# A change to a kernel

A Trainium2 kernel in Tile. Each change is traced through the code before it is run; then its result is given, and at the end why.

## The inputs

From the reference program:

~~~python
D_MODEL = 1024
BATCH = 1
SEQ = 1024
DEPTH = 1
D_RNN = D_MODEL
RNN_HEADS = 8
RNN_BLOCK = D_RNN // RNN_HEADS
RNN_CONV = 4
RG_C = 8.0
ATT_HEADS = 8
HEAD_DIM = 128
ATT_WIDTH = ATT_HEADS * HEAD_DIM
Q_BLOCK = 128
D_FF = 3 * D_MODEL
FFN_CONV = 3
EPS = 1e-6
IN_SPLITS = (D_RNN, D_RNN, ATT_WIDTH, ATT_WIDTH, ATT_WIDTH, D_MODEL, D_MODEL)
D_IN = sum(IN_SPLITS)
kernel_name = "hybrid_rglru_stickbreak_adaln_convffn"
_drawn_inputs = setup_inputs
def setup_inputs(seed: int = 0) -> dict:
    key = jax.random.key(seed)
    ks = jax.random.split(key, 24)
    n = jax.random.normal
    L, D = DEPTH, D_MODEL
    u = jax.random.uniform(ks[10], (L, D_RNN), minval=0.9, maxval=0.999)
    a0 = u ** (1.0 / RG_C)
    lam = jnp.log(a0) - jnp.log1p(-a0)
    return {
        "x": n(ks[0], (BATCH, SEQ, D), jnp.float32),
        "c": n(ks[1], (BATCH, D), jnp.float32),
        "ada_w": n(ks[2], (L, D, 6 * D), jnp.float32) * (0.5 * D ** -0.5),
        "ada_b": n(ks[3], (L, 6 * D), jnp.float32) * 0.01,
        "norm1_g": 1.0 + 0.05 * n(ks[4], (L, D), jnp.float32),
        "w_in": n(ks[5], (L, D, D_IN), jnp.float32) * D ** -0.5,
        "conv_w": n(ks[6], (L, RNN_CONV, D_RNN), jnp.float32) * RNN_CONV ** -0.5,
        "conv_b": n(ks[7], (L, D_RNN), jnp.float32) * 0.01,
        "rg_wa": n(ks[8], (L, RNN_HEADS, RNN_BLOCK, RNN_BLOCK), jnp.float32) * RNN_BLOCK ** -0.5,
        "rg_ba": n(ks[9], (L, D_RNN), jnp.float32) * 0.01,
        "rg_wx": n(ks[11], (L, RNN_HEADS, RNN_BLOCK, RNN_BLOCK), jnp.float32) * RNN_BLOCK ** -0.5,
        "rg_bx": n(ks[12], (L, D_RNN), jnp.float32) * 0.01,
        "rg_lambda": lam.astype(jnp.float32),
        "q_norm_g": 1.0 + 0.05 * n(ks[13], (L, HEAD_DIM), jnp.float32),
        "k_norm_g": 1.0 + 0.05 * n(ks[14], (L, HEAD_DIM), jnp.float32),
        "w_out": n(ks[15], (L, D, D), jnp.float32) * D ** -0.5,
        "norm2_g": 1.0 + 0.05 * n(ks[16], (L, D), jnp.float32),
        "ffn_up": n(ks[17], (L, D, 2 * D_FF), jnp.float32) * D ** -0.5,
        "ffn_conv_w": n(ks[18], (L, FFN_CONV, 2 * D_FF), jnp.float32) * FFN_CONV ** -0.5,
        "ffn_conv_b": n(ks[19], (L, 2 * D_FF), jnp.float32) * 0.01,
        "ffn_down": n(ks[20], (L, D_FF, D), jnp.float32) * D_FF ** -0.5,
    }
def setup_inputs(seed=0):
    import zlib
    import numpy as np
    out = dict(_drawn_inputs(seed))
    spreads = {}
    factors = {'ada_b': 2.856,
     'conv_b': 5.451,
     'rg_ba': 64.0,
     'rg_bx': 25.317,
     'q_norm_g': 8.0,
     'k_norm_g': 8.0,
     'ffn_conv_b': 8.0}
    for name, (base, spread) in spreads.items():
        noise = np.random.default_rng([zlib.crc32(name.encode()), seed]).standard_normal(out[name].shape)
        drawn = base * np.exp(spread * noise) if base else spread * noise
        out[name] = __import__('jax').numpy.asarray(drawn.astype(out[name].dtype))
    for name, factor in factors.items():
        out[name] = (out[name] * factor).astype(out[name].dtype)
    return out
~~~

## The kernel

This version passes the check below. Parts that the changes do not touch are left out, as marked.

~~~python
import math
from contextlib import ExitStack
import concourse.bass as bass
import concourse.tile as tile
from concourse import mybir
from concourse._compat import with_exitstack
from concourse.masks import make_identity
F32 = mybir.dt.float32
F32R = mybir.dt.float32r
I32 = mybir.dt.int32
BF16 = mybir.dt.bfloat16
AF = mybir.ActivationFunctionType
ALU = mybir.AluOpType
P = 128
S = 1024
D = 1024
NB = D // P
H2 = 512
HEADS = 8
DFF = 3072
NF = DFF // P
NK = NF // 2
EPS = 1e-6
RG_C = 8.0
COLS = [("g1", 8), ("cb", 8), ("ba", 8), ("bx", 8), ("lam", 8), ("g2", 8), ("gq", 1), ("gk", 1), ("cw", 32),
        ("ab", 48), ("fb", 48), ("fw", 144)]
BUFS = {"raw": 2, "wh": 4, "wl": 4, "pre": 4, "beta": 3, "sg": 4}
WHOLE = (5, 7)
AHEAD = 2000
@with_exitstack
def trunk(ctx, tc, x, x_t, c, cols, ada_t, w_in, rg_w, w_out, ffn_up, ffn_down, out):
    nc = tc.nc
    out = out[0]
    mm = nc.tensor.matmul
    act = nc.scalar.activation
    tt = nc.vector.tensor_tensor
    stt = nc.vector.scalar_tensor_tensor
    tsc = nc.vector.tensor_scalar
    cst = ctx.enter_context(tc.tile_pool(name="cst", bufs=1))
    A = ctx.enter_context(tc.tile_pool(name="A", bufs=32))
    B = ctx.enter_context(tc.tile_pool(name="B", bufs=8))
    W = ctx.enter_context(tc.tile_pool(name="W", bufs=2))
    def atile(name):
        return A.tile([P, H2], F32R, tag="a", name=name)
    def btile(name):
        return B.tile([P, S], F32, tag="b", name=name)
    def lo_of(out_, full, hi_):
        return tt(out=out_, in0=full, in1=hi_.bitcast(F32), op=ALU.subtract)
    ident = cst.tile([P, P], F32, name="ident")
    make_identity(nc, ident)
    sel = W.tile([P, 4, P], F32, tag="raw", name="sel").rearrange("p k m -> p (k m)")[:, :256].rearrange("p (a b) -> p a b", a=16)
# ... lines 52 to 54 left out
    selr = cst.tile([P, 16, 16], F32R, name="selr")
    nc.vector.tensor_copy(selr, sel)
    par = cst.tile([P, sum(k for _, k in COLS)], F32, name="par")
    nc.sync.dma_start(par, cols)
    mod = cst.tile([P, 48], F32, name="mod")
# ... lines 60 to 63 left out
    def col(name, j=0, k=1):
        return par[:, first[name] + j:first[name] + j + k]
    one = ExitStack()
    pp = one.enter_context(tc.tile_pool(name="m1p", bufs=1, space=bass.MemoryType.PSUM))
    cb = one.enter_context(tc.tile_pool(name="cb", bufs=1)).tile([P, D], F32, name="cb")
    gqs = cst.tile([P, 1], F32, name="gqs")
    def rsqrt(pool, src, p, n, scale, name):
        size = max(n, P) if pool is m1 else n
        m, r, t = (pool.tile([P, size], F32, tag=f"rs_{k}", name=f"{name}{k}", bufs=1)[:p, :n] for k in "mrt")
        y = pool.tile([P, size], I32, tag="rs_y", name=name + "y", bufs=1)[:p, :n]
        tsc(out=m, in0=src, scalar1=scale, scalar2=EPS, op0=ALU.mult, op1=ALU.add)
        tsc(out=y, in0=m.bitcast(I32), scalar1=1, scalar2=None, op0=ALU.logical_shift_right)
        tsc(out=y, in0=y, scalar1=-1.0, scalar2=float(0x5F3759DF), op0=ALU.mult, op1=ALU.add)
        cur = y.bitcast(F32)
        for _ in range(3):
            stt(out=t, in0=cur, scalar=-0.5, in1=cur, op0=ALU.mult, op1=ALU.mult)
            tt(out=t, in0=t, in1=m, op=ALU.mult)
            stt(out=r, in0=t, scalar=1.5, in1=cur, op0=ALU.add, op1=ALU.mult)
            cur = r
        return r
    hi = [[None, None] for _ in range(NB)]
    lo = [[None, None] for _ in range(NB)]
    s1 = cst.tile([P, NB], F32, name="s1")
    s2 = cst.tile([P, NB], F32, name="s2")
    sp8 = cst.tile([P, NB], F32, name="sp8")
    nsp8 = cst.tile([P, NB], F32, name="nsp8")
    m1 = one.enter_context(tc.tile_pool(name="m1", bufs=1))
    def wsplit(w, j, n, name, ahead=AHEAD, lo_eng=None):
        kk = 4 // n
        parts = []
        with tc.high_priority(offset=ahead):
            for i in range(NB // kk):
                raw = W.tile([P, kk, n * P], F32, tag="raw", name=f"{name}r{i}", bufs=2)
                for b in range(n):
                    nc.sync.dma_start(raw[:, :, b * P:(b + 1) * P], w[j + b, :, kk * i:kk * i + kk, :])
                wh = W.tile([P, kk, n * P], F32R, tag="wh", name=f"{name}h{i}", bufs=4)
                wl = W.tile([P, kk, n * P], F32R, tag="wl", name=f"{name}l{i}", bufs=4)
                nc.scalar.copy(wh, raw)
                (lo_eng or nc.vector).tensor_tensor(out=wl, in0=raw, in1=wh.bitcast(F32), op=ALU.subtract)
                parts.append((wh, wl))
        return parts
    def dot(t, n):
        stt(out=t, in0=t, scalar=1.0, in1=cb, op0=ALU.mult, op1=ALU.mult, accum_out=mod[:, n:n + 1])
    def modulate(t, n):
        dot(t, n)
        tt(out=mod[:, n:n + 1], in0=mod[:, n:n + 1], in1=col("ab", n), op=ALU.add)
    def halves(t, hf):
        return t[:, hf * H2:(hf + 1) * H2]
    def gemm(acc, parts, hi, lo, hfs, ks=range(NB)):
        for k in ks:
            wh, wl = parts[k // 4]
            for i, (w, r) in enumerate(((wh, hi), (wh, lo), (wl, hi))):
                for hf in hfs:
                    mm(acc[hf], w[:, k % 4], r[k][hf], start=(k == 0 and i == 0), stop=(k == NB - 1 and i == 2))
    ab1 = cst.tile([P, NB], F32, name="ab1")
    nc.vector.tensor_scalar_add(ab1, col("ab", 8, 8), 1.0)
    ada_rows = ada_t.rearrange("(n p) k -> n p k", p=P)
    def load_modulation(j):
        if j % 4 < 2:
            both = m1.tile([P, 2, D], F32, tag=("vh", "vl")[j % 4], name=f"ada{j}")
            sc, sh = both[:, 0], both[:, 1]
        else:
            sc, sh = (m1.tile([P, D], F32, tag=tag, name=f"ada{n}", bufs=2) for tag, n in (("al", 8 + j), ("ah", j)))
        nc.sync.dma_start(sc, ada_rows[8 + j])
        nc.sync.dma_start(sh, ada_rows[j])
        return sc, sh
    def scale_shift(j, sc, sh):
        dot(sc, 8 + j)
        dot(sh, j)
        stt(out=s1[:, j:j + 1], in0=mod[:, 8 + j:9 + j], scalar=ab1[:, j:j + 1], in1=col("g1", j),
            op0=ALU.add, op1=ALU.mult)
        tt(out=mod[:, j:j + 1], in0=mod[:, j:j + 1], in1=col("ab", j), op=ALU.add)
    def first_load(comp, rtag):
        raws = []
        for i in range(2):
            raw = (W if rtag == "raw" else m1).tile([P, 4, P], F32, tag=rtag, name=f"w{comp}_0r{i}", bufs=BUFS[rtag])
            nc.sync.dma_start(raw, w_in[comp * NB, :, 4 * i:4 * i + 4, :])
            raws.append(raw)
        return raws
    def first_split(comp, raws, htag, ltag):
        parts = []
        for i, raw in enumerate(raws):
            wh = (W if htag == "wh" else m1).tile([P, 4, P], F32R, tag=htag, name=f"w{comp}_0h{i}", bufs=BUFS[htag])
            wl = (W if ltag == "wl" else m1).tile([P, 4, P], F32R, tag=ltag, name=f"w{comp}_0l{i}", bufs=BUFS[ltag])
            nc.scalar.copy(wh, raw)
            parts.append((wh, wl))
        return parts
    def first_rest(comp, raws):
        for (wh, wl), raw in zip(first_w[comp], raws):
            lo_of(wl, raw, wh)
    ss = cst.tile([P, NB], F32, name="ss")
    FIRST = ((3, "acc"), (2, "z"), (6, "tp"))
    with tc.manual_schedule():
# ... lines 157 to 168 left out
        def squares(t):
            junk = m1.tile([P, D], F32, tag="y", name=f"junk1_{t}", bufs=2)
            act(junk, xr[t], AF.Square, accum_out=ss[:, t:t + 1])
        def weights(comp, htag, ltag):
            first_w[comp] = first_split(comp, raws[comp], htag, ltag)
            first_rest(comp, raws[comp])
        def norm(on_act):
            r = rsqrt(m1, ss, P, NB, 1.0 / D, "r1")
            for t in range(NB):
                if t in on_act:
                    act(xr[t], xr[t], AF.Identity, scale=r[:, t:t + 1])
                else:
                    tsc(out=xr[t], in0=xr[t], scalar1=r[:, t:t + 1], scalar2=None, op0=ALU.mult)
        def channels(n):
            j, hf = units[n]
            px = pp.tile([P, H2], F32, tag=("st", "py")[n % 2], name=f"px{j}_{hf}", bufs=1)
            for u in range(4):
                nc.tensor.transpose(px[:, u * P:(u + 1) * P], xr[4 * hf + u][:, j * P:(j + 1) * P], ident)
            hi[j][hf] = atile(f"hh{j}_{hf}")
            hn[n] = m1.tile([P, H2], F32, tag="prr", name=f"hn{j}_{hf}", bufs=4)
            for dst in (hi[j][hf], hn[n]):
                act(dst, px, AF.Identity, bias=mod[:, j:j + 1], scale=s1[:, j:j + 1])
        def rest(n):
            j, hf = units[n]
            lo[j][hf] = atile(f"hl{j}_{hf}")
            lo_of(lo[j][hf], hn.pop(n), hi[j][hf])
        units = [(j, hf) for j in range(NB) for hf in range(2)]
        first_acc = {comp: [pp.tile([P, H2], F32, tag=tag, name=f"acc{comp}_0_{hf}", bufs=2) for hf in range(2)]
# ... lines 197 to 207 left out
        for hf in range(2):
# ... lines 209 to 211 left out
        for n, (j, hf) in enumerate(units):
# ... lines 213 to 222 left out
    tu = cst.tile([P, NB], F32, name="tu")
    ts_ = cst.tile([P, NB], F32, name="ts_")
    tz = cst.tile([P, NB], F32, name="tz")
    act(tu, lam, AF.Abs)
    act(tu, tu, AF.Exp, scale=-1.0)
    nc.vector.tensor_scalar_add(ts_, tu, 2.0)
    nc.vector.reciprocal(ts_, ts_)
    tt(out=ts_, in0=ts_, in1=tu, op=ALU.mult)
    tt(out=tz, in0=ts_, in1=ts_, op=ALU.mult)
    nc.vector.memset(tu, 1.0 / 17)
    for m in (15, 13, 11, 9, 7, 5, 3, 1):
        tt(out=tu, in0=tu, in1=tz, op=ALU.mult)
        nc.vector.tensor_scalar_add(tu, tu, 1.0 / m)
    tt(out=tu, in0=tu, in1=ts_, op=ALU.mult)
    tsc(out=tz, in0=lam, scalar1=-1.0, scalar2=0.0, op0=ALU.mult, op1=ALU.max)
# ... lines 238 to 241 left out
    mix = []
    dram = ctx.enter_context(tc.tile_pool(name="dr", bufs=1, space=bass.MemoryType.DRAM))
    ybd = dram.tile([HEADS, P, S], F32, name="ybd")
    gts = dram.tile([2, D], F32, name="gts")
    rkd = dram.tile([HEADS, S], F32, name="rkd")
    x2d = dram.tile([NB, P, D], F32, name="x2d")
    yed = dram.tile([NF, P, S], F32, name="yed")
    td = dram.tile([NF, P, S], F32, name="td")
    wsd = dram.tile([8, NK, P, H2], F32, name="wsd")
    def proj(comp, h, evac):
        parts = wsplit(w_in, comp * NB + h, 1, f"w{comp}_{h}") if h or comp not in first_acc else None
        for hf in range(2):
            if parts:
                acc = pp.tile([P, H2], F32, tag="acc", name=f"acc{comp}_{h}_{hf}", bufs=2)
                gemm({hf: acc}, parts, hi, lo, (hf,))
            else:
                acc = first_acc[comp][hf]
            with tc.high_priority(offset=AHEAD):
                evac(hf, acc)
    def pre(name):
        return m1.tile([P, H2], F32, tag="pre", name=name, bufs=4)
    def prr(name):
        return m1.tile([P, H2], F32R, tag="prr", name=name, bufs=4)
    def squares(st, base, hf, acc, nm):
        sh, sq, sl_ = prr(f"sh{nm}"), pre(f"sq{nm}"), prr(f"sl{nm}")
        act(sh, acc, AF.Square)
        act(sq, acc, AF.Square)
        lo_of(sl_, sq, sh)
        for s_ in (sh, sl_):
            for t in range(4):
                row = base + 4 * hf + t
                mm(st, selr[:, row], s_[:, t * P:(t + 1) * P], start=(row == 0 and s_ is sh),
                   stop=(row == 15 and s_ is sl_))
    def qk(h):
        st = pp.tile([P, H2], F32, tag="st", name=f"st{h}", bufs=1)[:16, :P]
        kg = [None, None]
        def evac_k(hf, acc):
            kg[hf] = pre(f"kg{h}_{hf}")
            act(kg[hf], acc, AF.Identity, scale=col("gk"))
            squares(st, 0, hf, acc, f"k{h}_{hf}")
        qh = B.tile([P, S], F32R, tag="b", name=f"qh{h}")
        ql = B.tile([P, S], F32R, tag="b", name=f"ql{h}")
        def evac_q(hf, acc):
            act(halves(qh, hf), acc, AF.Identity, scale=gqs)
            stt(out=halves(ql, hf), in0=acc, scalar=gqs, in1=halves(qh, hf).bitcast(F32),
                op0=ALU.mult, op1=ALU.subtract)
            squares(st, 8, hf, acc, f"q{h}_{hf}")
        proj(3, h, evac_k)
        proj(2, h, evac_q)
        with tc.high_priority(offset=AHEAD):
            r16 = rsqrt(m1, st, 16, P, 1.0 / P, f"r{h}")
            ptr = pp.tile([P, H2], F32, tag="st", name=f"rt{h}", bufs=1)[:, :16]
            nc.tensor.transpose(ptr, r16, ident[:16, :16])
            rkq = m1.tile([P, 24], F32, tag="rkq", name=f"rkq{h}", bufs=2)
# ... lines 296 to 298 left out
            kh = B.tile([P, S], F32R, tag="b", name=f"kh{h}")
            kl = B.tile([P, S], F32R, tag="b", name=f"kl{h}")
            for hf in range(2):
                rb = m1.tile([P, H2], F32, tag="prr", name=f"rb{h}_{hf}", bufs=4)
# ... lines 303 to 307 left out
    def values(h):
        parts = wsplit(w_in, 4 * NB + h, 2, f"wv{h}")
        vh = m1.tile([P, NB, 2 * P], F32R, tag="vh", name=f"vh{h}")
        vl = m1.tile([P, NB, 2 * P], F32R, tag="vl", name=f"vl{h}")
        for tq in range(4):
            hf = tq // 2
            acc = pp.tile([P, H2], F32, tag="acc", name=f"accv{h}_{tq}", bufs=2)
# ... lines 315 to 328 left out
    def attention(h, y, qh, ql, kh, kl, rkq, vt):
        vh, vl = vt
        d0 = (h % 2) * P
        for g in range(NB // 2):
            nslab = (2 * g + 5) // 4
            ah = [m1.tile([P, 4, 2, P], F32R, tag="ah", name=f"ah{h}_{g}_{i}", bufs=2) for i in range(nslab)]
            al = [m1.tile([P, 4, 2, P], F32R, tag="al", name=f"al{h}_{g}_{i}", bufs=2) for i in range(nslab)]
            for e in range(2):
# ... lines 337 to 340 left out
                for i in range((qb + 4) // 4 - 1, -1, -1):
# ... lines 342 to 344 left out
                    z = pp.tile([P, H2], F32, tag="z", name=f"z{h}_{qb}_{i}", bufs=2)
# ... lines 346 to 348 left out
                    beta = m1.tile([P, H2], F32, tag="beta", name=f"beta{h}_{qb}_{i}", bufs=3)
                    st = m1.tile([P, H2 + 1], F32, tag="st", name=f"stk{h}_{qb}_{i}", bufs=3)
# ... lines 351 to 367 left out
                    tp = pp.tile([P, H2], F32, tag="tp", name=f"tp{h}_{qb}_{i}", bufs=2)
# ... lines 369 to 373 left out
            ada = m1.tile([P, D], F32, tag="ada", name=f"ada{h}_{g}")
            nc.sync.dma_start(ada, ada_rows[16 + 4 * h + g])
            with tc.issue_after(last_tt.ins):
                modulate(ada, 16 + 4 * h + g)
                down_sums(4 * h + g)
            py = pp.tile([P, H2], F32, tag="py", name=f"py{h}_{g}", bufs=1)
            nkb = 2 * g + 2
            for kb in range(nkb):
                e0 = 1 if kb == 2 * g + 1 else 0
                for i, (vv, aa) in enumerate(((vh, ah), (vh, al), (vl, ah))):
                    mm(py[:, e0 * P:2 * P], vv[:, kb, d0:d0 + P], aa[kb // 4][:, kb % 4, e0:2],
                       start=(kb == 0 and i == 0), stop=(kb == nkb - 1 and i == 2))
            nc.scalar.copy(y[:, 2 * g * P:(2 * g + 2) * P], py[:, :2 * P])
    wds = {}
    def down_sums(slot):
        for q in range(48 * slot // 32, 48 * (slot + 1) // 32):
            k, i = divmod(q, 4)
            if i == 0:
                wds[k] = [m1.tile([P, H2], F32, tag="wd", name=f"wd{k}_{n}", bufs=4) for n in range(4)]
                for t, (kh_, nf) in zip(wds[k], ((0, 0), (0, 1), (1, 1), (1, 0))):
                    r0 = (kh_ * NK + k) * P
                    nc.sync.dma_start(t, ffn_down[r0:r0 + P, nf * H2:(nf + 1) * H2])
            b = wds[k]
            n, dst, a, op, c_ = ((7, 2, 1, ALU.subtract, 2), (5, 1, 0, ALU.subtract, 1), (6, 0, 2, ALU.subtract, 0),
                                 (4, 3, 3, ALU.add, 0))[i]
            tt(out=b[dst], in0=b[a], in1=b[c_], op=op)
            nc.sync.dma_start(wsd[n, k], b[dst])
    def gate_b(h):
        sg = []
        def evac_g(hf, acc):
            g = m1.tile([P, H2], F32, tag="sg", name=f"sg{h}_{hf}", bufs=4)
            act(g, acc, AF.Sigmoid)
            sg.append(g)
        proj(6, h, evac_g)
        return sg
    def gate_row(i):
        n = (16, 40)[i]
        ptr = pp.tile([P, H2], F32, tag="st", name=f"gt{i}p", bufs=1)[:NB, :P]
        nc.tensor.transpose(ptr, mod[:, n:n + 8], ident)
        row = m1.tile([P, P], F32, tag="rs_m", name=f"gt{i}r")[:NB]
        nc.vector.tensor_copy(row, ptr)
        nc.sync.dma_start(gts[i].rearrange("(t p) -> t p", p=P), row)
    for h in range(HEADS):
        y = m1.tile([P, S], F32, tag="y", name=f"yb{h}", bufs=2)
# ... lines 418 to 427 left out
        for hf in range(2):
# ... lines 429 to 437 left out
    fps = banks.enter_context(tc.tile_pool(name="fps", bufs=2, space=bass.MemoryType.PSUM))
    def acc_tile(name):
        return fps.tile([P, S], F32, tag="acc", name=name, bufs=3)
    m3 = ctx.enter_context(tc.tile_pool(name="m3", bufs=2, side="right"))
    wo = [[None, None] for _ in range(NB)]
    with ExitStack() as both:
        wo1 = both.enter_context(tc.tile_pool(name="wo1", bufs=1))
        def wo_rows(k, tags=None):
            h_, l_ = [], []
            for hf in range(2):
                raw = W.tile([P, H2], F32, tag="raw", name=f"wor{k}_{hf}", bufs=2)
                nc.sync.dma_start(raw, w_out[k * P:(k + 1) * P, hf * H2:(hf + 1) * H2])
                for lst, nm in ((h_, "h"), (l_, "l")):
                    if tags:
                        tag, n = tags[len(h_) + len(l_)]
                        lst.append(m2.tile([P, H2], F32R, tag=tag, name=f"wo{nm}{k}_{hf}", bufs=n))
                    else:
                        lst.append(wo1.tile([P, H2], F32R, tag=f"wo{nm}{k}_{hf}", name=f"wo{nm}{k}_{hf}"))
                nc.scalar.copy(h_[hf], raw)
                lo_of(l_[hf], raw, h_[hf])
            wo[k] = (h_, l_)
        m2 = both.enter_context(tc.tile_pool(name="m2", bufs=2))
        def proj2(comp, h):
            parts = wsplit(w_in, comp * NB + h, 1, f"w{comp}_{h}")
            acc = acc_tile(f"acc{comp}_{h}")
            gemm([halves(acc, 0), halves(acc, 1)], parts, hi, lo, (0, 1))
            return acc
        def t2(tag, h, hf, dt=F32, bufs=2):
            return m2.tile([P, H2], dt, tag=tag, name=f"{tag}{h}_{hf}", bufs=bufs)
        order = [None]
        def act_next(*args, **kw):
            with tc.issue_after(order[0]) if order[0] is not None else ExitStack():
                order[0] = act(*args, **kw).ins
        def lru_head(h):
            acc = proj2(0, h)
            raw = m2.tile([P, 2, P], F32, tag="rg", name=f"rg{h}")
            nc.sync.dma_start(raw, rg_w[h])
            gh = m2.tile([P, 2, P], F32R, tag="rgh", name=f"rgh{h}")
            gl = m2.tile([P, 2, P], F32R, tag="rgl", name=f"rgl{h}")
# ... lines 477 to 490 left out
            for hf in range(2):
# ... lines 492 to 494 left out
                for i, (b, nm, lst) in enumerate((("ba", "r", rs), ("bx", "i", is_))):
                    pg = fps.tile([P, H2], F32, tag="px", name=f"pg{h}_{hf}_{b}", bufs=2)
# ... lines 497 to 526 left out
        def gate(comp, h, func):
            acc = proj2(comp, h)
            gs = []
            for hf in range(2):
                gs.append(t2(f"gate{comp}", h, hf))
                with tc.high_priority(offset=AHEAD):
                    act_next(gs[hf], halves(acc, hf), func)
            return gs
        gt1 = wo1.tile([P, D], F32, name="gt1", bufs=1)
        nc.sync.dma_start(gt1, gts[0:1].broadcast_to((P, D)))
        for h in range(HEADS):
            mix.append(btile(f"mix{h}"))
            nc.sync.dma_start(mix[h], ybd[h])
            head = lru_head(h)
            gelu = gate(1, h, AF.Gelu_apprx_tanh)
            hs = lru_tail(h, *head)
            ga = gate(5, h, AF.Sigmoid) if h >= len(early_ga) else [halves(early_ga[h], hf) for hf in range(2)]
            for g in (gelu, ga):
                for hf in range(2):
                    tt(out=hs[hf], in0=hs[hf], in1=g[hf], op=ALU.mult)
            for hf in range(2):
                tt(out=halves(mix[h], hf), in0=halves(mix[h], hf), in1=hs[hf], op=ALU.add)
            if 2 <= h < 6:
                wo_rows(h - 2)
        mh = [[None, None] for _ in range(NB)]
        ml = [[None, None] for _ in range(NB)]
        for hf in range(2):
            for k in range(NB):
                mh[k][hf] = atile(f"mh{k}_{hf}")
                ml[k][hf] = atile(f"ml{k}_{hf}")
                nc.scalar.copy(mh[k][hf], halves(mix[k], hf))
                lo_of(ml[k][hf], halves(mix[k], hf), mh[k][hf])
                if hf == 0 and k < 4:
                    wo_rows(4 + k, [(("xh", 1), ("xl", 1), ("xc", 2), ("xc", 2)), (("r", 2), ("r", 2), ("th", 2), ("th", 2)),
                                    (("i", 2), ("i", 2), ("aa", 2), ("aa", 2)),
                                    (("gate1", 2), ("gate1", 2), ("gate5", 2), ("gate5", 2))][k])
        x2 = []
        def out_block(t):
            hf, ts_ = t // 4, slice((t % 4) * P, (t % 4 + 1) * P)
            xt = btile(f"x2_{t}")
            nc.sync.dma_start(xt, x[t * P:(t + 1) * P, :])
            acc = acc_tile(f"ao{t}")
            for k in range(NB):
                wh, wl = wo[k]
                for i, (m, w) in enumerate(((mh, wh), (mh, wl), (ml, wh))):
                    for nf in range(2):
                        mm(halves(acc, nf), m[k][hf][:, ts_], w[nf],
                           start=(k == 0 and i == 0), stop=(k == NB - 1 and i == 2))
            for nf in range(2):
                og = m2.tile([P, H2], F32, tag="hs", name=f"og{t}_{nf}")
                tt(out=og, in0=halves(acc, nf), in1=halves(gt1, nf), op=ALU.mult)
                tt(out=halves(xt, nf), in0=og, in1=halves(xt, nf), op=ALU.add)
            x2.append(xt)
            nc.sync.dma_start(x2d[t], xt)
            junk = m2.tile([P, D], BF16, tag="hs", name=f"junk2_{t}")
            ss = m3.tile([P, 1], F32, tag="ss", name=f"ss2_{t}")
            act(junk, xt, AF.Square, accum_out=ss)
            r2 = rsqrt(m3, ss, P, 1, 1.0 / D, f"r2_{t}")
            act(xt, xt, AF.Identity, scale=r2)
        def bank_tile(name):
            return halves(acc_tile(name), 0)
        def normed(hf, j, dsts):
            px = fps.tile([P, H2], F32, tag="px", name=f"px2{hf}_{j}", bufs=2)
            for u in range(4):
                nc.tensor.transpose(px[:, u * P:(u + 1) * P], x2[4 * hf + u][:, j * P:(j + 1) * P], ident)
            for dst in dsts:
                act(dst, px, AF.Identity, bias=mod[:, 24 + j:25 + j], scale=s2[:, j:j + 1])
        Bm = {n: ([None] * 4, [None] * 4) for n in range(1, 8)}
        for t in range(4):
            out_block(t)
        for n, j0 in ((1, 0), (2, 4)):
            for i in range(4):
                h_, l_ = atile(f"b{n}h{i}"), atile(f"b{n}l{i}")
                hn = m3.tile([P, H2], F32, tag="hn", name=f"hn0_{j0 + i}", bufs=3)
# ... lines 601 to 603 left out
        def in_turn(tag, name, dt, n_w, n_f, count={}):
            n = count[tag] = count.get(tag, -1) + 1
            if n % (n_w + n_f) < n_w:
                return W.tile([P, H2], dt, tag=tag, name=name, bufs=n_w)
            return F.tile([P, H2], dt, tag=tag, name=name, bufs=n_f)
        def part_tiles(f, n):
            if n == 5:
                return [F.tile([P, H2], F32R, tag=f"x1{a}", name=f"u{a}{f}_5", bufs=2) for a in "hl"]
            return [in_turn(f"w{a}", f"u{a}{f}_{n}", F32R, 4, 1) for a in "hl"]
        def split(full, h_, l_):
            nc.scalar.copy(h_, full)
            lo_of(l_, full, h_)
        EARLY = 6
        ups, ys, cs, raw, banks_of = {}, {}, {}, {}, {}
        def piece(f, row, half):
            return ffn_up[f + NF * row, :, 4 * half:4 * half + 4, :]
        def blk(t):
            return t.rearrange("p (k m) -> p k m", k=4)
        def parts_of(f, n, key):
            h_, l_ = part_tiles(f, n)
            split(raw[f, key], h_, l_)
            ups[f, n] = h_, l_
        def early_load(f, n, t):
            raw[f, n] = t
            nc.sync.dma_start(blk(t), piece(f, 0, n - 1))
        def w_raw(name):
            return W.tile([P, H2], F32, tag="raw", name=name, bufs=2)
# ... lines 631 to 634 left out
        for t in range(4, NB):
            out_block(t)
    H = ctx.enter_context(tc.tile_pool(name="H", bufs=24, reuse_waits="tile"))
    F = ctx.enter_context(tc.tile_pool(name="F", bufs=1, reuse_waits="tile"))
    def htile(name, dt=F32R):
        return H.tile([P, H2], dt, tag="h", name=name)
    RAWS = {"R": 3, "Q": 2, "a": 1, "d": 2}
    def load(f, key, row, half):
        raw[f, key] = F.tile([P, H2], F32, tag=f"raw{key}", name=f"{key}{f}", bufs=RAWS[key])
        nc.sync.dma_start(blk(raw[f, key]), piece(f, row, half))
    def add(f, key, row, half):
        nc.gpsimd.dma_start(blk(raw[f, key]), piece(f, row, half), accum_op=ALU.add)
    def x1(f):
        parts_of(f, 5, "R")
        add(f, "R", 0, 0)
    def x2_(f):
        parts_of(f, 6, "R")
        add(f, "R", 0, 1)
    def x3(f):
        parts_of(f, 7, "Q")
    def x4(f):
        parts_of(f, 3, "R")
    def a11(f):
        parts_of(f, 1, "Q")
        add(f, "Q", 1, 0)
    def a12(f):
        parts_of(f, 2, "a")
    def a22(f):
        parts_of(f, 4, "d")
    def load_r(f):
        load(f, "R", 1, 0)
        add(f, "R", 1, 1)
    def load_q(f):
        load(f, "Q", 0, 0)
        if f < EARLY:
            add(f, "Q", 1, 0)
    def load_a(f):
        if f >= EARLY:
            load(f, "a", 0, 1)
    def load_d(f):
        load(f, "d", 1, 1)
    def product(bank, f, n, first, last):
        w = ups.pop((f, n))
        for k in range(4):
            ks = slice(k * P, (k + 1) * P)
            for i, (a, b) in enumerate(((0, 0), (0, 1), (1, 0))):
                mm(bank, w[a][:, ks], Bm[n][b][k], start=(first and k == 0 and i == 0),
                   stop=(last and k == 3 and i == 2), skip_group_check=True)
    def early(f, n):
        if n == 1:
            banks_of[f] = bank_tile(f"e{f}"), F.tile([P, S], F32, tag="es", name=f"es{f}", bufs=3)
        bank, es = banks_of[f]
        product(bank, f, n, n == 1, n == 2)
        nc.scalar.copy(halves(es, 2 - n), bank)
        if n == 2:
            nc.sync.dma_start(yed[f], es)
# ... lines 691 to 693 left out
        def taps(i, d):
            j, y = ((f, ys[f][0]), (NF + f, ys[f][1]))[i]
            if d == 0:
                cs[f, i] = btile(f"c{j}")
                act(cs[f, i], y, AF.Identity, bias=col("fb", j), scale=col("fw", 2 * 48 + j))
            else:
                stt(out=cs[f, i][:, d:], in0=y[:, :S - d], scalar=col("fw", (2 - d) * 48 + j), in1=cs[f, i][:, d:],
                    op0=ALU.mult, op1=ALU.add)
        def gate():
            act(cs[f, 0], cs[f, 0], AF.Gelu_apprx_tanh)
        def finish():
            tt(out=cs[f, 0], in0=cs[f, 0], in1=cs[f, 1], op=ALU.mult)
            nc.sync.dma_start(td[f], cs[f, 0])
        return [[lambda: taps(0, 0), lambda: taps(0, 1)], [lambda: taps(0, 2), lambda: taps(1, 0)],
                [lambda: taps(1, 1)], [gate, lambda: taps(1, 2)], [finish]]
    def load_yg(f):
        if f < EARLY:
            begun_early[f] = btile(f"yg{f}")
            nc.sync.dma_start(begun_early[f], yed[f])
    def begin(f):
        if f >= NF:
            return
        bx = bank_tile(f"bx{f}")
        if f < EARLY:
            yg = begun_early.pop(f)
            product(bx, f, 6, True, False)
            yv = F.tile([P, S], F32, tag="es", name=f"yv{f}", bufs=3)
# ... lines 721 to 726 left out
    def up(f, extra={}):
        is_early = f < EARLY
        bx, yg, yv = begun.pop(f)
# ... lines 730 to 733 left out
        by = bank_tile(f"by{f}")
# ... lines 735 to 743 left out
        else:
# ... lines 745 to 752 left out
            conv_ = dict(enumerate(conv_, 1))
        def total(dst, bank):
            if is_early:
                tt(out=dst, in0=bank, in1=p1, op=ALU.add)
            else:
                nc.scalar.copy(dst, bank)
        for slot, n in enumerate(order, 1):
# ... lines 760 to 763 left out
            elif n == 2:
                bz = fps.tile([P, H2], F32, tag="px", name=f"bz{f}", bufs=2)
# ... lines 766 to 794 left out
    t4s = [F.tile([P, H2], F32, tag="raw", name=f"t4_{i}", bufs=4) for i in range(4)]
    def keep(n, i, full, tile_):
        Bm[n][0][i], Bm[n][1][i] = tile_(f"b{n}h{i}"), tile_(f"b{n}l{i}")
        split(full, Bm[n][0][i], Bm[n][1][i])
    with tc.high_priority(offset=AHEAD):
        def early_raw(q, key):
            t = F.tile([P, H2], F32, tag=f"raw{key}", name=f"e{q}", bufs=RAWS[key]) if key else w_raw(f"e{q}")
            early_load(*turns[q], t)
# ... lines 803 to 811 left out
    def second_half(i):
        normed(1, i, (b12[i],))
        normed(1, 4 + i, (b22[i],))
        t3[i] = m3.tile([P, H2], F32, tag="hn", name=f"t3_{i}", bufs=3)
        tt(out=t3[i], in0=b12[i], in1=b22[i], op=ALU.subtract)
        plus_parts(t2s[i], t3[i], 1, i, ALU.subtract)
        stt(out=b12[i], in0=t2s[i], scalar=-1.0, in1=b22[i], op0=ALU.mult, op1=ALU.subtract)
    def plus_parts(dst, src, n, i, op):
        for part in Bm[n]:
            tt(out=dst, in0=src, in1=part[i].bitcast(F32), op=op)
            src = dst
    def t4(i):
        plus_parts(t4s[i], t2s[i], 2, i, ALU.add)
    def early_part(q):
        if q < 2 * EARLY:
            f, n = turns[q]
            parts_of(f, n, n)
            if q == 6:
                early_load(*turns[11], F.tile([P, H2], F32, tag="rawa", name="e11", bufs=RAWS["a"]))
# ... lines 831 to 842 left out
    with tc.manual_schedule():
        for s_ in range(2 * EARLY + 1):
# ... lines 845 to 855 left out
        ORDER = (1, 2, 7, 6, 5, 3, 4)
# ... lines 857 to 859 left out
        at = [0, 0]
        gt2 = [F.tile([P, H2], F32, tag=f"x1{a}", name=f"gt2{a}", bufs=2) for a in "hl"]
        for hf in range(2):
            nc.sync.dma_start(gt2[hf], halves(gts[1:2], hf).broadcast_to((P, H2)))
        def act_block(k, kh_, hf):
            return td[kh_ * NK + k][:, hf * H2:(hf + 1) * H2]
        def own(name, count=[0]):
            tag, bufs = (("rawR", 3), ("rawQ", 2), ("rawd", 2))[count[0] % 3]
            count[0] += 1
            return F.tile([P, H2], F32, tag=tag, name=name, bufs=bufs)
        def down_load(s_, side):
            n, k = steps[s_]
            if side:
# ... lines 873 to 891 left out
            draws[s_, side] = t
        def down_part(s_, side):
            n, k = steps[s_]
            dparts[s_, side] = atile(f"d{side}h{s_}"), atile(f"d{side}l{s_}")
            t = draws.pop((s_, side))
            split(t, *dparts[s_, side])
            if not side and n in (1, 7, 6):
                nc.gpsimd.dma_start(t, act_block(k, n != 1, n != 6), accum_op=ALU.add)
        def prepare(n):
            for _ in range(n):
                if at[1] == len(todo):
                    return
                while at[0] < min(at[1] + 8, len(todo)):
                    down_load(*todo[at[0]])
                    at[0] += 1
                down_part(*todo[at[1]])
                at[1] += 1
# ... lines 909 to 911 left out
        fps = ctx.enter_context(tc.tile_pool(name="dps", bufs=4, space=bass.MemoryType.PSUM, reuse_waits="tile"))
        later = [do for step in conv_steps(NF - 1) for do in step]
        def banks4(at, name):
            return [fps.tile([P, H2], F32, tag=f"d{b}", name=f"{name}{t}", bufs=1) for t, b in enumerate(at)]
        def x2_half(t, nf):
            xt = halves(btile(f"x3_{t}_{nf}"), 0)
            nc.sync.dma_start(xt, x2d[t][:, nf * H2:(nf + 1) * H2])
            return xt
        def store(t, nf, src):
            nc.sync.dma_start(out[t * P:(t + 1) * P, nf * H2:(nf + 1) * H2], src)
        def gated(blocks, mul=True, keep_=False):
            xts = {}
            def fetch(t, nf):
                xts[t, nf] = x2_half(t, nf)
            gate_ = [lambda b=b: tt(out=b[2], in0=b[2], in1=gt2[b[1]], op=ALU.mult) for b in blocks]
            return ([lambda b=b: fetch(*b[:2]) for b in blocks] + (gate_ if mul else []) +
                    [lambda b=b: tt(out=b[2], in0=b[2], in1=xts[b[:2]], op=ALU.add) for b in blocks] +
                    ([] if keep_ else [lambda b=b: store(*b) for b in blocks]))
        p1s, us, vs = ([htile(f"{n}s{t}", F32) for t in range(4)] for n in ("p1", "u", "v"))
        for b in range(8):
            fps.tile([P, H2], F32, tag=f"d{b}", name=f"d{b}", bufs=1)
        bx_, by_ = banks4((6, 7, 2, 3), "dx"), {}
        def closed(n, t):
# ... lines 935 to 953 left out
            elif n == 4:
                tt(out=us[t], in0=by_[4][t], in1=us[t], op=ALU.add)
                store(4 + t, 0, us[t])
        def down_step(s_, t):
            n, k = steps[s_]
            bank = (by_[n] if n in by_ else bx_)[t]
            for i, (a, w) in enumerate(((0, 0), (0, 1), (1, 0))):
                mm(bank, dparts[s_, 0][a][:, t * P:(t + 1) * P], dparts[s_, 1][w],
                   start=(n in (1, 2, 7, 4) and k == 0 and i == 0), stop=(n in (2, 7, 3, 4) and k == NK - 1 and i == 2),
                   skip_group_check=True)
            if k == NK - 1:
                closed(n, t)
        LAST = 4
        for s_, (n, k) in enumerate(steps):
# ... lines 968 to 982 left out
    def blocks(w):
        return w.reshape(NB, P, -1, P).transpose(2, 1, 0, 3)
# ... lines 985 to 1001 left out
def kernel(**inputs):
# ... lines 1003 to 1006 left out
    for name, a in lay_out(inputs).items():
        arrays[f"in_{name}_dram"] = a
        args.append(nc.dram_tensor(f"in_{name}_dram", a.shape, mybir.dt.from_np(a.dtype), kind="ExternalInput").ap())
    args.append(nc.dram_tensor("out_0_dram", (1, S, D), F32, kind="ExternalOutput").ap())
# ... lines 1011 to 1015 left out
~~~

## The check

Each version is built for the chip and then run in the instruction-level simulator with its race detector on. The run must end, and the outputs must be finite and agree with the reference within bounds. A version can fail by a data race, a semaphore race, a deadlock, NaN or inf, wrong values, a read of memory that it has not written, or a refusal by the build. The simulator fills memory that was never written with NaN and refuses most reads of bytes that still belong to an earlier tile. Tile gives a tile its slot at its first write; tiles of one tag take their slots in the order in which the code first writes them, while other ready work may be reordered; a deadlock over slots is found when the kernel is built.

## Change 1, to the kernel above

~~~diff
--- before.py
+++ after.py
@@ -68,7 +68,7 @@
     cb = one.enter_context(tc.tile_pool(name="cb", bufs=1)).tile([P, D], F32, name="cb")
     gqs = cst.tile([P, 1], F32, name="gqs")
     def rsqrt(pool, src, p, n, scale, name):
-        size = max(n, P) if pool is m1 else n
+        size = max(n, P) if pool is m1 else 4
         m, r, t = (pool.tile([P, size], F32, tag=f"rs_{k}", name=f"{name}{k}", bufs=1)[:p, :n] for k in "mrt")
         y = pool.tile([P, size], I32, tag="rs_y", name=name + "y", bufs=1)[:p, :n]
         tsc(out=m, in0=src, scalar1=scale, scalar2=EPS, op0=ALU.mult, op1=ALU.add)
@@ -248,6 +248,7 @@
     yed = dram.tile([NF, P, S], F32, name="yed")
     td = dram.tile([NF, P, S], F32, name="td")
     wsd = dram.tile([8, NK, P, H2], F32, name="wsd")
+    osd = dram.tile([8, NB // 2, P, H2], F32, name="osd")
     def proj(comp, h, evac):
         parts = wsplit(w_in, comp * NB + h, 1, f"w{comp}_{h}") if h or comp not in first_acc else None
         for hf in range(2):
@@ -375,7 +376,7 @@
             nc.sync.dma_start(ada, ada_rows[16 + 4 * h + g])
             with tc.issue_after(last_tt.ins):
                 modulate(ada, 16 + 4 * h + g)
-                down_sums(4 * h + g)
+                weight_sums(4 * h + g)
             py = pp.tile([P, H2], F32, tag="py", name=f"py{h}_{g}", bufs=1)
             nkb = 2 * g + 2
             for kb in range(nkb):
@@ -385,19 +386,20 @@
                        start=(kb == 0 and i == 0), stop=(kb == nkb - 1 and i == 2))
             nc.scalar.copy(y[:, 2 * g * P:(2 * g + 2) * P], py[:, :2 * P])
     wds = {}
-    def down_sums(slot):
-        for q in range(48 * slot // 32, 48 * (slot + 1) // 32):
+    def weight_sums(slot):
+        for q in range(2 * slot, 2 * slot + 2):
             k, i = divmod(q, 4)
+            w, kept, kk, k0 = (ffn_down, wsd, NK, k) if k < NK else (w_out, osd, NB // 2, k - NK)
             if i == 0:
                 wds[k] = [m1.tile([P, H2], F32, tag="wd", name=f"wd{k}_{n}", bufs=4) for n in range(4)]
                 for t, (kh_, nf) in zip(wds[k], ((0, 0), (0, 1), (1, 1), (1, 0))):
-                    r0 = (kh_ * NK + k) * P
-                    nc.sync.dma_start(t, ffn_down[r0:r0 + P, nf * H2:(nf + 1) * H2])
+                    r0 = (kh_ * kk + k0) * P
+                    nc.sync.dma_start(t, w[r0:r0 + P, nf * H2:(nf + 1) * H2])
             b = wds[k]
             n, dst, a, op, c_ = ((7, 2, 1, ALU.subtract, 2), (5, 1, 0, ALU.subtract, 1), (6, 0, 2, ALU.subtract, 0),
                                  (4, 3, 3, ALU.add, 0))[i]
             tt(out=b[dst], in0=b[a], in1=b[c_], op=op)
-            nc.sync.dma_start(wsd[n, k], b[dst])
+            nc.sync.dma_start(kept[n, k0], b[dst])
     def gate_b(h):
         sg = []
         def evac_g(hf, acc):
@@ -439,23 +441,8 @@
     def acc_tile(name):
         return fps.tile([P, S], F32, tag="acc", name=name, bufs=3)
     m3 = ctx.enter_context(tc.tile_pool(name="m3", bufs=2, side="right"))
-    wo = [[None, None] for _ in range(NB)]
     with ExitStack() as both:
         wo1 = both.enter_context(tc.tile_pool(name="wo1", bufs=1))
-        def wo_rows(k, tags=None):
-            h_, l_ = [], []
-            for hf in range(2):
-                raw = W.tile([P, H2], F32, tag="raw", name=f"wor{k}_{hf}", bufs=2)
-                nc.sync.dma_start(raw, w_out[k * P:(k + 1) * P, hf * H2:(hf + 1) * H2])
-                for lst, nm in ((h_, "h"), (l_, "l")):
-                    if tags:
-                        tag, n = tags[len(h_) + len(l_)]
-                        lst.append(m2.tile([P, H2], F32R, tag=tag, name=f"wo{nm}{k}_{hf}", bufs=n))
-                    else:
-                        lst.append(wo1.tile([P, H2], F32R, tag=f"wo{nm}{k}_{hf}", name=f"wo{nm}{k}_{hf}"))
-                nc.scalar.copy(h_[hf], raw)
-                lo_of(l_[hf], raw, h_[hf])
-            wo[k] = (h_, l_)
         m2 = both.enter_context(tc.tile_pool(name="m2", bufs=2))
         def proj2(comp, h):
             parts = wsplit(w_in, comp * NB + h, 1, f"w{comp}_{h}")
@@ -532,8 +519,6 @@
                 with tc.high_priority(offset=AHEAD):
                     act_next(gs[hf], halves(acc, hf), func)
             return gs
-        gt1 = wo1.tile([P, D], F32, name="gt1", bufs=1)
-        nc.sync.dma_start(gt1, gts[0:1].broadcast_to((P, D)))
         for h in range(HEADS):
             mix.append(btile(f"mix{h}"))
             nc.sync.dma_start(mix[h], ybd[h])
@@ -546,43 +531,95 @@
                     tt(out=hs[hf], in0=hs[hf], in1=g[hf], op=ALU.mult)
             for hf in range(2):
                 tt(out=halves(mix[h], hf), in0=halves(mix[h], hf), in1=hs[hf], op=ALU.add)
-            if 2 <= h < 6:
-                wo_rows(h - 2)
-        mh = [[None, None] for _ in range(NB)]
-        ml = [[None, None] for _ in range(NB)]
-        for hf in range(2):
-            for k in range(NB):
-                mh[k][hf] = atile(f"mh{k}_{hf}")
-                ml[k][hf] = atile(f"ml{k}_{hf}")
-                nc.scalar.copy(mh[k][hf], halves(mix[k], hf))
-                lo_of(ml[k][hf], halves(mix[k], hf), mh[k][hf])
-                if hf == 0 and k < 4:
-                    wo_rows(4 + k, [(("xh", 1), ("xl", 1), ("xc", 2), ("xc", 2)), (("r", 2), ("r", 2), ("th", 2), ("th", 2)),
-                                    (("i", 2), ("i", 2), ("aa", 2), ("aa", 2)),
-                                    (("gate1", 2), ("gate1", 2), ("gate5", 2), ("gate5", 2))][k])
-        x2 = []
-        def out_block(t):
-            hf, ts_ = t // 4, slice((t % 4) * P, (t % 4 + 1) * P)
-            xt = btile(f"x2_{t}")
-            nc.sync.dma_start(xt, x[t * P:(t + 1) * P, :])
-            acc = acc_tile(f"ao{t}")
-            for k in range(NB):
-                wh, wl = wo[k]
-                for i, (m, w) in enumerate(((mh, wh), (mh, wl), (ml, wh))):
-                    for nf in range(2):
-                        mm(halves(acc, nf), m[k][hf][:, ts_], w[nf],
-                           start=(k == 0 and i == 0), stop=(k == NB - 1 and i == 2))
-            for nf in range(2):
-                og = m2.tile([P, H2], F32, tag="hs", name=f"og{t}_{nf}")
-                tt(out=og, in0=halves(acc, nf), in1=halves(gt1, nf), op=ALU.mult)
-                tt(out=halves(xt, nf), in0=og, in1=halves(xt, nf), op=ALU.add)
-            x2.append(xt)
-            nc.sync.dma_start(x2d[t], xt)
-            junk = m2.tile([P, D], BF16, tag="hs", name=f"junk2_{t}")
-            ss = m3.tile([P, 1], F32, tag="ss", name=f"ss2_{t}")
-            act(junk, xt, AF.Square, accum_out=ss)
-            r2 = rsqrt(m3, ss, P, 1, 1.0 / D, f"r2_{t}")
-            act(xt, xt, AF.Identity, scale=r2)
+        KO = NB // 2
+        gt1 = wo1.tile([P, D], F32, name="gt1", bufs=1)
+        nc.sync.dma_start(gt1, gts[0:1].broadcast_to((P, D)))
+        def keep_tile(tag, n, name):
+            return m2.tile([P, H2], F32, tag=tag, name=name, bufs=n)
+        p1s = [keep_tile(*a, f"p1s{t}") for t, a in enumerate((("xc", 2), ("xc", 2), ("xh", 1), ("xl", 1)))]
+        us = [keep_tile(tag, 2, f"us{t}") for t, tag in enumerate(("r", "r", "i", "i"))]
+        vs = [keep_tile(tag, 2, f"vs{t}") for t, tag in enumerate(("th", "th", "aa", "aa"))]
+        x2s = [keep_tile(tag, 2, f"x2s{t}") for t, tag in enumerate(("gate1", "gate1", "gate5", "gate5"))]
+        x1s = [W.tile([P, H2], F32, tag="wl", name=f"x1s{t}", bufs=4) for t in range(KO)]
+        x2, x2h, oparts = {}, {}, {}
+        def ptile(s_, name):
+            return wo1.tile([P, H2], F32R, tag="op", name=name, bufs=16) if s_ % 12 < 4 else atile(name)
+        def out_parts(s_, n, k):
+            left = {1: halves(mix[k], 0), 2: halves(mix[KO + k], 0), 4: halves(mix[KO + k], 1), 5: x1s[k], 6: x2s[k],
+                    3: x2s[k], 7: halves(mix[k], 1)}[n]
+            right = W.tile([P, H2], F32, tag="raw", name=f"or{n}_{k}", bufs=2)
+            if n < 4:
+                r0 = (k if n == 1 else KO + k) * P
+                nc.sync.dma_start(right, w_out[r0:r0 + P, n // 3 * H2:(n // 3 + 1) * H2])
+            else:
+                nc.sync.dma_start(right, osd[n, k])
+            oparts[s_] = []
+            for side, full in enumerate((left, right)):
+                h_, l_ = ptile(s_, f"o{side}h{s_}"), ptile(s_, f"o{side}l{s_}")
+                nc.scalar.copy(h_, full)
+                lo_of(l_, full, h_)
+                oparts[s_].append((h_, l_))
+        def out_mm(s_, n, k, t, bank):
+            (lh, ll), (rh, rl) = oparts[s_]
+            for i, (a, b) in enumerate(((lh, rh), (lh, rl), (ll, rh))):
+                mm(bank[t], a[:, t * P:(t + 1) * P], b, start=(n in (1, 2, 7) and k == 0 and i == 0),
+                   stop=(n in (2, 3, 4) and k == KO - 1 and i == 2), skip_group_check=True)
+        def product_out(n, bank, close):
+            for k in range(KO):
+                s_ = 4 * OUT.index(n) + k
+                if s_ not in oparts:
+                    out_parts(s_, n, k)
+                for t in range(4):
+                    out_mm(s_, n, k, t, bank)
+                    if k == KO - 1:
+                        with tc.high_priority(offset=AHEAD):
+                            close(t)
+        def gated_sum(t, nf, full, from_=None):
+            xin = W.tile([P, H2], F32, tag="wh", name=f"xi{t}_{nf}", bufs=4)
+            nc.sync.dma_start(xin, x[t * P:(t + 1) * P, nf * H2:(nf + 1) * H2])
+            tt(out=full, in0=full if from_ is None else from_, in1=halves(gt1, nf), op=ALU.mult)
+            def rest_():
+                tt(out=full, in0=full, in1=xin, op=ALU.add)
+                nc.sync.dma_start(x2d[t][:, nf * H2:(nf + 1) * H2], full)
+                junk = m2.tile([P, D], BF16, tag="hs", name=f"junk2_{t}_{nf}")
+                act(junk[:, :H2], full, AF.Square, accum_out=ss2[:, 2 * t + nf:2 * t + nf + 1])
+                x2h[t, nf] = full
+            return rest_
+        def over_norm(t0, n):
+            sums_ = m3.tile([P, 4], F32, tag="ssum", name=f"ssum{t0}")[:, :n]
+            both_ = ss2[:, 2 * t0:2 * (t0 + n)].rearrange("p (t f) -> p t f", f=2)
+            tt(out=sums_, in0=both_[:, :, 0], in1=both_[:, :, 1], op=ALU.add)
+            r2 = rsqrt(m3, sums_, P, n, 1.0 / D, f"r2_{t0}")
+            for t in range(t0, t0 + n):
+                x2[t] = btile(f"x2n{t}")
+                act(halves(x2[t], 0), x2h[t, 0], AF.Identity, scale=r2[:, t - t0:t - t0 + 1])
+                tsc(out=halves(x2[t], 1), in0=x2h[t, 1], scalar1=r2[:, t - t0:t - t0 + 1], scalar2=None, op0=ALU.mult)
+        OUT = (1, 2, 6, 5, 3, 7, 4)
+        ss2 = m3.tile([P, 2 * NB], F32, tag="ss2", name="ss2", bufs=1)
+        pair = [acc_tile(f"ox{i}") for i in range(2)]
+        bx = [halves(pair[t // 2], t % 2) for t in range(4)]
+        third = acc_tile("oz")
+        bz = [halves(third, 0), halves(third, 1)] + [fps.tile([P, H2], F32, tag="px", name=f"oz{t}", bufs=2) for t in range(2)]
+        product_out(1, bx, lambda t: nc.scalar.copy(p1s[t], bx[t]))
+        for k in range(KO):
+            tt(out=x1s[k], in0=halves(mix[k], 1), in1=halves(mix[KO + k], 1), op=ALU.add)
+            tt(out=x2s[k], in0=x1s[k], in1=halves(mix[k], 0), op=ALU.add)
+            tt(out=halves(mix[k], 1), in0=halves(mix[k], 1), in1=halves(mix[k], 0), op=ALU.add)
+        product_out(2, bz, lambda t: tt(out=p1s[t], in0=bz[t], in1=p1s[t], op=ALU.add))
+        product_out(6, bx, lambda t: nc.scalar.copy(us[t], bx[t]))
+        for t in range(4):
+            gated_sum(t, 0, p1s[t])()
+        for k in range(KO):
+            tt(out=x2s[k], in0=x2s[k], in1=halves(mix[KO + k], 0), op=ALU.add)
+        product_out(5, bx, lambda t: nc.scalar.copy(vs[t], bx[t]))
+        c12 = [W.tile([P, H2], F32, tag="wl", name=f"c12_{t}", bufs=4) for t in range(4)]
+        ends = {}
+        def close3(t):
+            ends[t] = gated_sum(t, 1, c12[t], bx[t])
+        product_out(3, bx, close3)
+        for n in (7, 4):
+            for k in range(KO):
+                out_parts(4 * OUT.index(n) + k, n, k)
         def bank_tile(name):
             return halves(acc_tile(name), 0)
         def normed(hf, j, dsts):
@@ -592,8 +629,12 @@
             for dst in dsts:
                 act(dst, px, AF.Identity, bias=mod[:, 24 + j:25 + j], scale=s2[:, j:j + 1])
         Bm = {n: ([None] * 4, [None] * 4) for n in range(1, 8)}
-        for t in range(4):
-            out_block(t)
+        with tc.high_priority(offset=AHEAD):
+            for t in range(4):
+                ends.pop(t)()
+            over_norm(0, 4)
+        pair = [acc_tile(f"oy{i}") for i in range(2)]
+        by = [halves(pair[t // 2], t % 2) for t in range(4)]
         for n, j0 in ((1, 0), (2, 4)):
             for i in range(4):
                 h_, l_ = atile(f"b{n}h{i}"), atile(f"b{n}l{i}")
@@ -632,8 +673,16 @@
         for f, n in turns[:4]:
             early_load(f, n, w_raw(f"e{n}_{f}"))
             parts_of(f, n, n)
-        for t in range(4, NB):
-            out_block(t)
+        product_out(7, by, lambda t: tt(out=vs[t], in0=by[t], in1=vs[t], op=ALU.subtract))
+        for t in range(4):
+            gated_sum(4 + t, 1, vs[t])()
+        for t in range(4):
+            for k in range(KO):
+                out_mm(4 * OUT.index(4) + k, 4, k, t, by)
+            tt(out=us[t], in0=by[t], in1=us[t], op=ALU.subtract)
+            gated_sum(4 + t, 0, us[t])()
+            if t > 1:
+                over_norm(*((4, 3), (7, 1))[t - 2])
     H = ctx.enter_context(tc.tile_pool(name="H", bufs=24, reuse_waits="tile"))
     F = ctx.enter_context(tc.tile_pool(name="F", bufs=1, reuse_waits="tile"))
     def htile(name, dt=F32R):
~~~

### Trace

1. Hunks in diff order.
- `rsqrt`: tile width becomes 4 for pools other than `m1`. Touches the m3 tags rs_m, rs_r, rs_t, rs_y.
- `osd`: new DRAM tile [8, 4, P, H2].
- `down_sums` becomes `weight_sums`: 2 q per slot, `w_out` added, m1 tag "wd".
- `wo`, `wo_rows`, `mh`, `ml` and `out_block` are removed.
- New: seven block products, m2 tags reused for p1s, us, vs, x2s; W tag "wl" for x1s and c12; W tag "wh" for `xin`; W tag "raw" for right operands; wo1 tag "op" (16 bufs); A tiles; PSUM tags acc and px; m3 tags ss2 and ssum; B tiles `x2n`.
- First half: deferred `ends`, then `over_norm(0, 4)`; `by` on two acc tiles.
- Second half: products 7 and 4, `gated_sum(4 + t, ...)` and `over_norm` after the four early weight splits.

2. `weight_sums`: slots 0..31 give q = 0..63, so k = 0..15. k = 0..11 takes ffn_down, k = 12..15 takes w_out with k0 = 0..3. The last q is 63, k = 15, i = 3. Rows reach (1*4+3)*128+128 = 1024, inside `w_out`. The buffers start as B11, B12, B22, B21. The writes give 7: B12-B22; 5: B11-B12; 6: B12-B22-B11; 4: B21+B12-B22-B11. Each overwritten buffer's old value is not needed later: b[2] is already the difference when i = 2 reads it. All 16 planes of osd that are read (n = 4 to 7) are written.

3. Is the algebra right? A11 = mix[k] half 0, A12 = mix[4+k] half 0, A21 and A22 the second halves. x1s = A21+A22, x2s = x1s+A11, then mix[k] half 1 = A21+A11, in that code order, so x1s sees the old A21. M1+M6 = U sits in `bx` because product 6 has no start. U+M5 = A11·B12-(A11+A21+A22)·B22. M3 uses x2s+A12 against B22 (`n // 3` = 1), and the sum is A11·B12+A12·B22 = C12. C11 = M1+M2 by `p1s`. M7-(U+M5) = A21·B12+A22·B22 = C22, matching `vs` SUBTRACT. M7+M4-U = A21·B11+A22·B21 = C21, matching `us`. The arithmetic holds.

4. PSUM. `pair` and `third` are three acc tiles of two banks each, six banks, and px holds two. Each halves view is one 2 KiB bank, as the Trainium skill requires of a matmul output. Starts are at n = 1, 2, 7 with k = 0, i = 0; products 6, 5, 3 add onto bits set by product 1, and 4 onto 7. No second group starts in a bank while it is open. Reads of partial sums between products are ordered by Tile, and the Trainium skill allows a synchronised mid-group read. `oy0`, `oy1` reuse acc slots, leaving one acc slot for `e0`.

5. A and op slots. s_ 0..3, 12..15, 24..27 use op, four tiles each, 16 slots. Products 2 and 6 take 32 A tiles, 3 and 7 the next 32. Bm[1] and Bm[2] then take 16, freed by product 3; product 7's 16 remain until its matmuls. 16+16 = 32, so it fits. wo1 stays at 16 tiles of 2 KiB plus gt1, the same as the removed 16 tags plus gt1. m3 grows by a few small columns.

6. B slots. Eight mix tiles fill B. x2n0..3 need four; mix[0..3] last read in product 7's `out_parts`, which precede `over_norm(0, 4)`. That closes. `rsqrt` on n = 4, 3, 1 fits width 4. ss2 has 16 columns, each written by an `accum_out` before `over_norm` reads it.

7. W tag "wl": x1s holds four slots until product 5's parts; c12 is first written in `close3`, after those reads. c12 is read last by `over_norm(0, 4)`, before the early splits write their wl tiles. No cycle here.

8. W tag "wh", four slots. First group: xi0_0..xi3_0, whose adds run at once, so they release. Second: xi0_1..xi3_1, held until `ends.pop(t)()`, also before the splits. Then `for f, n in turns[:4]` runs `parts_of(f, n, n)`. `part_tiles` calls `in_turn("wh", ..., 4, 1)`, whose counts 0..3 all go to `W.tile(..., bufs=4)`. All four wh slots now belong to `ups` for the first four turns. Who releases them? Only `product`, through `ups.pop((f, n))`, called from `early`, which comes later in the code.

9. Next the code runs `gated_sum(4 + t, 1, vs[t])`, whose `xin = W.tile([P, H2], F32, tag="wh", ...)` is a fifth wh tile. Tag order puts its DMA after the four ups tiles, so it must wait for an `early` matmul. The removed `out_block(4..7)` took its x rows in `btile` and never touched wh, so this wait is new. Eight xin tiles queue this way.

10. Can `early` run before xin? Its matmul operands are ups tiles, Bm[1] from x2[0..3], and the third acc slot; none needs xin. Products 7 and 4 on TensorE do not need xin either, because only `rest_` adds it. One freed slot would serve all eight xin in turn. So escape depends on an early product being placed before the waiting adds.

11. Against that: the early stage sits in the later `with tc.manual_schedule()` block, and its surroundings lean on F and H tiles. F opens after `both` closes, so where it takes the space of m2 (raw tiles), its writes wait for us and vs to be released. The release of us and vs waits for the second-half adds, which wait for xin, which waits for ups. If any such F write, or any x2[4..7] use, is ordered ahead of the first early product, the ring closes: xin -> wh slot -> early product -> F write -> vs/us release -> add -> xin. The same ring closes if the block is placed only after all code before it. Lines 845 to 855 are left out, so the order inside the block is not visible.

12. Tag order also puts the later W part (count 5) behind all eight xin tiles. A block kept in code order then waits on second-half adds. That does not itself form a ring once one ups slot is released.

13. Weighing: values, banks, A, B, op and wl close by their lines. The remaining fault is the wh tag, four slots filled with tiles released only by later products, followed by eight tiles that the second half needs. It is the first place where nothing in the preceding code can free a slot. A deadlock over slots, found at build, is the forecast; it would pass only if the scheduler lifts the first early product ahead of the blocked adds.

Verdict before the run: it deadlocks (chance of passing: 30 in 100).

### Result

The version passed the check.

## Why change 1 passed

A near version deadlocked:

~~~text
DeadlockException: Deadlock detected!
Tile x2n1_9405 (needed by I-9407, InstTensorScalarPtr from kernel.py::595) is waiting for a slot of tag 'b' of pool 'B' (bufs=8); all of that tag's slots are held by mix0_6932, mix1_7136, mix2_7340, mix3_7544, mix5_8017, mix6_8286, mix7_8555, x2n0_9402.
Tile px20_2_9441 (needed by I-9442, InstMatmult from kernel.py::624) is waiting for a slot of tag 'px' of pool 'fps' (bufs=2); all of that tag's slots are held by px20_0_9419, px20_1_9430.
Tile ul1_1_9513 (needed by I-9515, InstTensorTensor from kernel.py::48) is waiting for a slot of tag 'wl' of pool 'W' (bufs=4); all of that tag's slots are held by c12_1_9265, c12_2_9266, c12_3_9267, ul0_1_9507.
[cut]
~~~

From that version to this one:

~~~diff
--- before.py
+++ after.py
@@ -568,5 +568,6 @@
             for k in range(KO):
                 s_ = 4 * OUT.index(n) + k
-                out_parts(s_, n, k)
+                if s_ not in oparts:
+                    out_parts(s_, n, k)
                 for t in range(4):
                     out_mm(s_, n, k, t, bank)
@@ -617,4 +618,7 @@
             ends[t] = gated_sum(t, 1, c12[t], bx[t])
         product_out(3, bx, close3)
+        for n in (7, 4):
+            for k in range(KO):
+                out_parts(4 * OUT.index(n) + k, n, k)
         def bank_tile(name):
             return halves(acc_tile(name), 0)
@@ -673,6 +677,4 @@
         for t in range(4):
             gated_sum(4 + t, 1, vs[t])()
-        for k in range(KO):
-            out_parts(4 * OUT.index(4) + k, 4, k)
         for t in range(4):
             for k in range(KO):
~~~

The message's first wait is in pool `B`. `tag="b"` has 8 slots, all taken by `mix` before `over_norm(0, 4)` needs four for `x2n0` to `x2n3`. `mix0` to `mix3` are last read as the left operand of product 7, `halves(mix[k], 1)`, and `mix4` to `mix7` by product 4.

The loop `for n in (7, 4):` with `out_parts(4 * OUT.index(n) + k, n, k)` stands before `over_norm`, the `Bm` tiles and the early splits; `if s_ not in oparts` stops a second split. So the `mix` slots can free first.

The near version lacks both. There product 7's parts are `atile`s written after the `Bm` tiles, which need `normed`, hence `x2[0..3]`. The message shows the result: `x2n1` waits on a pool holding seven `mix` tiles and `x2n0`. Only `mix4` was gone, likely because product 4's first left split, an "op" tile, ran ahead. The `px` and `wl` waits are likely downstream: `c12_1` to `c12_3` are still held because their normalisation waits.

The deciding rule, slots granted at first write and in code order within a tag, comes from the stated check. The near version's deadlock was found while building, so it gives no program. This version's pass is a simulator result.

On a chip. No chip run of this version is shown, and a pass in the simulator leaves that open.

The trace in hindsight. Steps 11 and 13 turned the slot wait of steps 8 and 9 into a deadlock. Step 9's wait is real: `tag="wh"` holds four `ups` tiles before `xin` for `4 + t`. But step 10 had already found the exit: the first early matmul needs no `xin`, and one freed slot serves the eight in turn.

Step 11 then closed the ring through an `F` write ahead of that product. Printed code says otherwise for the early tile: `early` calls `product(bank, f, n, n == 1, n == 2)` before `nc.scalar.copy(halves(es, 2 - n), bank)`, and a slot is taken at first write, not at `F.tile`. The remaining link, an order inside the unprinted block, was assumed and made into the verdict. Step 13's "nothing in the preceding code can free a slot" proves only a wait, since other ready work may be reordered.

Step 6 closed the decisive `B` risk correctly, and step 13 counted it as closed. That an early product ran before the `xin` loads for `4 + t` follows from step 9 and the pass.

To carry over. When tiles of a full tag are replaced by new ones, check that the last reads of the old tiles can run without anything that needs the new ones, including the slots those reads' own outputs take. A wait counts as a deadlock only when every link back to it is printed.
